# A change to a kernel

A Trainium2 kernel in raw Bass. Each change is traced through the code before it is run; then its result is given, and at the end why.

## The inputs

From the reference program:

~~~python
D_MODEL = 2048
BATCH = 1
SEQ = 256
DEPTH = 1
DEC_BATCH = 8
DEC_SEQ = 8
PAST_LEN = 2048
PAGE_SIZE = 128
D_MIX = 2 * D_MODEL
D_SSM = D_MIX // 2
D_CONV = D_MIX - D_SSM
SSD_HEAD_DIM = 64
SSD_HEADS = D_SSM // SSD_HEAD_DIM
SSD_GROUPS = 4
SSD_REP = SSD_HEADS // SSD_GROUPS
SSD_STATE = 128
SSD_CONV_W = 4
SSD_CHUNK = 128
D_XBC = D_SSM + 2 * SSD_GROUPS * SSD_STATE
CONF_CONV_W = 31
D_FF = 4 * D_MODEL
Z_END = D_SSM
XBC_END = Z_END + D_XBC
DT_END = XBC_END + SSD_HEADS
N_IN = DT_END + 2 * D_CONV
EPS = 1e-6
kernel_name = "hymba_ssd_conformer_sandwich_decoder_step"
_drawn_inputs = setup_inputs
def setup_inputs(seed: int = 0) -> dict:
    key = jax.random.key(seed)
    ks = jax.random.split(key, 24)
    nrm = lambda k, s, sc: jax.random.normal(k, s, jnp.float32) * sc
    dt0 = jnp.exp(jax.random.uniform(ks[8], (DEPTH, SSD_HEADS), jnp.float32) * (math.log(0.1) - math.log(0.001)) + math.log(0.001))
    dt_bias = dt0 + jnp.log(-jnp.expm1(-dt0))
    a_log = jnp.log(jax.random.uniform(ks[9], (DEPTH, SSD_HEADS), jnp.float32, 1.0, 16.0))
    return {
        "x_prompt": nrm(ks[0], (BATCH, SEQ, D_MODEL), 1.0),
        "x_sample": nrm(ks[1], (DEC_BATCH, DEC_SEQ, D_MODEL), 1.0),
        "state_ssm": nrm(ks[2], (DEPTH, DEC_BATCH, SSD_HEADS, SSD_HEAD_DIM, SSD_STATE), 0.3),
        "state_ssd_conv": nrm(ks[3], (DEPTH, DEC_BATCH, SSD_CONV_W - 1, D_XBC), 1.0),
        "state_conformer_conv": nrm(ks[4], (DEPTH, DEC_BATCH, CONF_CONV_W - 1, D_CONV), 0.5),
        "w_in": nrm(ks[5], (DEPTH, D_MODEL, N_IN), D_MODEL ** -0.5),
        "ssd_conv_w": nrm(ks[6], (DEPTH, SSD_CONV_W, D_XBC), SSD_CONV_W ** -0.5),
        "ssd_conv_b": nrm(ks[7], (DEPTH, D_XBC), 0.02),
        "dt_bias": dt_bias,
        "a_log": a_log,
        "d_skip": 1.0 + nrm(ks[10], (DEPTH, SSD_HEADS), 0.1),
        "ssd_norm_w": 1.0 + nrm(ks[11], (DEPTH, D_SSM), 0.05),
        "conf_conv_w": nrm(ks[12], (DEPTH, CONF_CONV_W, D_CONV), CONF_CONV_W ** -0.5),
        "conf_conv_b": nrm(ks[13], (DEPTH, D_CONV), 0.02),
        "conf_norm_w": 1.0 + nrm(ks[14], (DEPTH, D_CONV), 0.05),
        "conf_norm_b": nrm(ks[15], (DEPTH, D_CONV), 0.02),
        "w_out": nrm(ks[16], (DEPTH, D_MIX, D_MODEL), D_MIX ** -0.5),
        "norm_pre_mix": 1.0 + nrm(ks[17], (DEPTH, D_MODEL), 0.05),
        "norm_post_mix": 1.0 + nrm(ks[18], (DEPTH, D_MODEL), 0.05),
        "norm_pre_mlp": 1.0 + nrm(ks[19], (DEPTH, D_MODEL), 0.05),
        "norm_post_mlp": 1.0 + nrm(ks[20], (DEPTH, D_MODEL), 0.05),
        "w_up": nrm(ks[21], (DEPTH, D_MODEL, D_FF), D_MODEL ** -0.5),
        "w_down": nrm(ks[22], (DEPTH, D_FF, D_MODEL), D_FF ** -0.5),
    }
def setup_inputs(seed=0):
    import zlib
    import numpy as np
    out = dict(_drawn_inputs(seed))
    spreads = {}
    factors = {'conf_conv_b': 3.335, 'conf_norm_b': 6.93}
    for name, (base, spread) in spreads.items():
        noise = np.random.default_rng([zlib.crc32(name.encode()), seed]).standard_normal(out[name].shape)
        drawn = base * np.exp(spread * noise) if base else spread * noise
        out[name] = __import__('jax').numpy.asarray(drawn.astype(out[name].dtype))
    for name, factor in factors.items():
        out[name] = (out[name] * factor).astype(out[name].dtype)
    return out
~~~

## The kernel

This version passes the check below. Parts that the changes do not touch are left out, as marked.

~~~python
from contextlib import ExitStack
import numpy as np
import concourse.bass as bass
from concourse import mybir
F32 = mybir.dt.float32
F32R = mybir.dt.float32r
BF16 = mybir.dt.bfloat16
ALU = mybir.AluOpType
ACT = mybir.ActivationFunctionType
ds = bass.ds
P = 128
D = 2048
NT = D // P
SEQ = 256
NB, DS = 8, 8
TOK = SEQ + NB * DS
HEADS, HD, GROUPS, STATE = 32, 64, 4, 128
D_XBC = D + 2 * GROUPS * STATE
NX = D_XBC // P
TAPS, XTAPS = 31, 4
HALO, XHALO = TAPS - 1, XTAPS - 1
D_FF = 4 * D
COL_Z, COL_XBC, COL_DT, COL_GLU = 0, D, D + D_XBC, D + D_XBC + HEADS
# ... lines 24 to 33 left out
R_CONV, R_CB, R_NW, R_NB, R_SSD, R_PREMIX, R_POSTMIX, R_PREMLP, R_POSTMLP, R_XW, R_XB, R_DSKIP = (
    1, 32, 33, 34, 35, 36, 37, 38, 39, 40, 44, 0)
NROW = 45
Q_DT, Q_GLU, Q_XBC, Q_Z, Q_WC, Q_WS, Q_MLP = 0, 1, 17, 29, 37, 45, 53
# ... lines 38 to 42 left out
class Steps:
    def __init__(self, sem):
        self.sem, self.at, self.made = sem, 0, 0
    def inc(self, ins):
        ins.then_inc(self.sem, 1)
        self.at = self.at + 1
        self.made += 1
        return self.at
    def enter(self, i, first, per):
        self.top, self.per, self.first = self.at, per, first
        self.at = (i - first) * per + self.top
        self.made = 0
    def leave(self, turns):
        assert self.made == self.per, (self.made, self.per)
        self.at = self.top + turns * self.per
def build(nc, x_prompt, x_sample, state_ssm, state_ssd_conv, state_conf, w_in, ssd_conv_w, ssd_conv_b,
# ... lines 59 to 61 left out
    with ExitStack() as ctx:
        def sem(name):
            return ctx.enter_context(nc.semaphore(name))
# ... lines 65 to 67 left out
        def place(name, shape, dt=F32, at=None):
            size = int(np.prod(shape[1:])) * (2 if dt == BF16 else 4)
            size = -(-size // 32) * 8
            off = cursor[0] if at is None else at
            if at is None:
                cursor[0] += size
            assert off + size <= 53200, (name, off, size)
            return nc.alloc_sbuf_tensor_at(name, shape, dt, offset=base + 4 * off)
        a_off = 0
        ahi = place("ahi", [P, NT, TOK], F32R)
        alo = place("alo", [P, NT, TOK], F32R)
        raw = place("raw", [P, 4, 4, 256])
        whi = place("whi", [P, 4, 4, 256], F32R)
        wlo = place("wlo", [P, 4, 4, 256], F32R)
# ... lines 82 to 86 left out
        xn = place("xn", [P, 3, D], at=ar)
        xt0 = place("xt0", [P, NT, TOK], at=ar + 6144)
        cst = place("cst", [4 * HALO, 2, D], at=ar + 11264)
        sst = place("sst", [NB * XHALO, D_XBC], at=ar + 15360)
        prow = place("prow", [NROW, D], at=ar + 18432)
        prow2 = place("prow2", [XTAPS + 1, D_XBC - D], at=ar + 20480)
# ... lines 93 to 109 left out
        par = place("par", [P, NT, NROW])
        sw = place("sw", [P, NX, XTAPS + 1])
        ident = place("ident", [P, P])
        identb = place("identb", [P, P], BF16)
        ones = place("ones", [P, P])
# ... lines 115 to 124 left out
        rb = place("rb", [P, TOK])
# ... lines 126 to 136 left out
        msum = place("msum", [P, TOK])
        own = cursor[0]
        sqb = place("sqb", [P, 4, TOK])
# ... lines 140 to 145 stand in the diff
        hb = place("hb", [HEADS, 3, TOK], BF16, at=ar + 18432 + 9 * TOK)
        wgt = place("wgt", [P, 2, TOK], at=sm)
        h0 = place("h0", [P, 2, NB, P], at=sm + 640)
# ... lines 149 to 159 left out
        ps = ctx.enter_context(nc.psum_tensor("ps", [P, 8, 512], F32))
        raw_ready = [sem(f"raw_ready{s}") for s in range(4)]
        hi_done, weights_used = sem("hi_done"), sem("weights_used")
        lo_done = [sem(f"lo_done{s}") for s in range(4)]
        ahi_done, act_ready = sem("ahi_done"), sem("act_ready")
        read_act, read_dve = sem("read_act"), sem("read_dve")
        pool_turn, act_turn = sem("pool_turn"), sem("act_turn")
# ... lines 167 to 172 stand in the diff
        par_trans, par_copied, par_done = sem("par_trans"), sem("par_copied"), sem("par_done")
        rooted = sem("rooted")
        ss_done, diag_done, rb_mm, rb_done = sem("ss_done"), sem("diag_done"), sem("rb_mm"), sem("rb_done")
        cst_trans, cst_done, sst_trans, sst_done = (
            sem("cst_trans"), sem("cst_done"), sem("sst_trans"), sem("sst_done"))
        xt_stored, halo_zero = sem("xt_stored"), sem("halo_zero")
        dt_act, dt_dve, dt_trans, dt_ready = sem("dt_act"), sem("dt_dve"), sem("dt_trans"), sem("dt_ready")
# ... lines 180 to 210 left out
        in_k, ssd_k, conf_k, up_k = rows(w_in2, 0), rows(w_out2, 0), rows(w_out2, D), rows(w_up2, 0)
# ... lines 212 to 216 left out
        def v_sample1(t, lo, hi):
            return vx[:, t, PEXT:VLEN].rearrange("p (b j) -> p b j", b=NB)[:, :, lo:hi]
# ... lines 219 to 228 left out
        def _(sp):
            for c in range(2):
                sp.dma_start(xn[:, c, :], x_prompt[0, c * P:(c + 1) * P, :]).then_inc(x_in[c], 16)
            sp.dma_start(xn[0:NB * DS, 2, :], x_sample.rearrange("b s d -> (b s) d")).then_inc(x_in[2], 16)
            def load(src, pair, kq, width=256):
# ... lines 234 to 246 stand in the diff
            with sp.Fori(0, 4) as i:
                body(in_k, Q_Z, (COL_Z + 512 * i, COL_Z + 512 * i + 256), i)
            with sp.Fori(0, 4) as i:
                body(conf_k, Q_WC, (512 * i, 512 * i + 256), i)
            with sp.Fori(0, 4) as i:
                body(ssd_k, Q_WS, (512 * i, 512 * i + 256), i)
            with sp.Fori(0, 4) as q:
# ... lines 254 to 261 left out
        def _(pool):
# ... lines 263 to 289 left out
            for m, one in ((sel, 1.0), (nsel, -1.0)):
                for part in range(3):
                    v = st.inc(pool.affine_select(out=m[:], in_=m[:], compare_op=ALU.not_equal, fill=one,
                                                  base=-HEADS * part, pattern=[[-1, HEADS]],
                                                  channel_multiplier=1))
                    pool.wait_ge(pool_step, v)
            v = st.inc(pool.affine_select(out=blk[:], in_=blk[:], compare_op=ALU.is_ge, fill=0.0, base=-64,
                                          pattern=[[-DS, NB]], channel_multiplier=1))
# ... lines 298 to 303 stand in the diff
            pool.dma_start(sst[:], state_ssd_conv[0].rearrange("b j d -> (b j) d")).then_inc(sst_in, 16)
            pool.dma_start(dcol[:, 0:1], dt_bias.rearrange("o h -> h o")).then_inc(dcol_in, 16)
            pool.dma_start(dcol[:, 1:2], a_log.rearrange("o h -> h o")).then_inc(dcol_in, 16)
            pool.dma_start(s_cc[0, :, 0:HALO - DS, :], state_conf[0, :, DS:HALO, :]).then_inc(old_rows, 16)
            pool.memset(xe[:, :, :, 0:XHALO], 0.0)
            pool.memset(msum[:], 0.0)
            pool.wait_ge(x_trans, NT)
            pool.wait_ge(xt_stored, 16)
            pool.memset(vx[:, :, 0:HALO], 0.0).then_inc(halo_zero, 1)
# ... lines 313 to 323 left out
            def store_v(i):
                pool.wait_ge(vtok_ready, i + 1)
                pool.dma_start(p_cc[0, 0, :, ds(256 * i, 256)], vtok[0:HALO, :]).then_inc(vout, 16)
                pool.dma_start(s_cc[0, :, HALO - DS:HALO, ds(256 * i, 256)], vtok[HALO:VNEW, :]
                               ).then_inc(vout, 16)
            def sum_tile(j):
# ... lines 330 to 333 left out
                st.inc(pool.tensor_tensor(seqs(msum[:, SEQ:TOK]), seqs(msum[:, SEQ:TOK]),
                                          v_sample1(j, 0, DS), ALU.add))
            def split(pair0, i, c):
                pair, kq = pair0 + 2 * i + (c + 2) // 4, (c + 2) % 4
                pool.wait_ge(hi_done, 4 * pair + kq + 1)
                pool.tensor_tensor(wlo[:, kq, :, :], raw[:, kq, :, :], whi[:, kq, :, :].bitcast(F32),
# ... lines 340 to 346 stand in the diff
                split(Q_GLU, i, 6)
                split(Q_GLU, i, 7)
                gather_v(i)
# ... lines 350 to 359 stand in the diff
                    pool.wait_ge(xwt_done, i)
                plain()
# ... lines 362 to 420 left out
            pool.wait_ge(act_ready, 2 * NT)
# ... lines 422 to 433 left out
            pool.dma_start(xr[:], xt_dram.rearrange("p (t n) -> p t n", t=NT)).then_inc(xr_in, 16)
# ... lines 435 to 474 left out
        def _(act):
            def root(out, mean_square):
                act.activation(out, mean_square, ACT.Sqrt, bias=eps[:, 0:1]).then_inc(rooted, 1)
            def expect_root():
                act.activation(eps[0:1, 1:2], eps[0:1, 0:1], ACT.Sqrt)
            def split(pair, kq, width=256):
                act.wait_ge(raw_ready[kq], 16 * (pair + 1))
                if not (isinstance(pair, int) and pair == 0):
                    act.wait_ge(weights_used, 4 * pair + kq - 3)
# ... lines 484 to 489 stand in the diff
                         (R_POSTMLP, norm_post_mlp)):
                act.dma_start(prow[r:r + 1, :], w).then_inc(par_in, 16)
            act.dma_start(prow[R_XW:R_XW + XTAPS, :], ssd_conv_w[0, :, 0:D]).then_inc(par_in, 16)
            act.dma_start(prow[R_XB:R_XB + 1, :], ssd_conv_b[:, 0:D]).then_inc(par_in, 16)
            act.dma_start(dsk[:], d_skip).then_inc(dsk_in, 16)
# ... lines 495 to 500 stand in the diff
                act.wait_ge(x_in[c], 16)
                if c:
                    act.wait_ge(ss_done, c)
# ... lines 504 to 537 stand in the diff
                    act.wait_ge(cst_trans, t + 1)
                    act.activation(v_sample1(t, 0, HALO), ps[:, 6 + t % 2, 0:NB * HALO].rearrange(
                        "p (b j) -> p b j", b=NB), ACT.Copy).then_inc(cst_done, 1)
            def xconv_states(h):
                act.wait_ge(sst_trans, h + 1)
                act.activation(xs[:, 12 * h:12 * h + 12, :], ps[:, 5, 0:288].rearrange("p (t r) -> p t r", t=12),
# ... lines 544 to 550 stand in the diff
                if c == 1:
                    act.wait_ge(dt_dve, 1)
                    act.activation(hw[:, 1, :], hw[:, 2, :], ACT.Exp, scale=-1.0)
                    act.activation(dcol[:, 1:2], dcol[:, 1:2], ACT.Exp).then_inc(dt_act, 1)
                if c == 3:
                    act.wait_ge(dt_dve, 2)
                    act.activation(hw[:, 6, :], hw[:, 5, :], ACT.Exp)
                    act.activation(hw[:, 7, :], hw[:, 4, :], ACT.Exp).then_inc(dt_act, 1)
                if c == 7:
                    act.wait_ge(dt_trans, 1)
# ... lines 561 to 567 stand in the diff
            def v_rows(i):
                act.wait_ge(vt_done, i + 1)
                if not (isinstance(i, int) and i == 0):
                    act.wait_ge(vout, 32 * i)
                act.activation(vtok[:], ps[0:VNEW, 5, 0:256], ACT.Copy).then_inc(vtok_ready, 1)
            def conv_begin(j):
                act.wait_ge(conv_turn, j + 1)
                k = TAPS - 1
                w, b = par[:, j, R_CONV + k:R_CONV + k + 1], par[:, j, R_CB:R_CB + 1]
                act.activation(vacc()[:, 0:SEQ], vx[:, j, k:k + SEQ], ACT.Identity, scale=w, bias=b)
# ... lines 578 to 600 stand in the diff
                if not (isinstance(i, int) and i == 0):
                    act.wait_ge(xconv_done, r - 1)
                    act.wait_ge(xw_ready, r - 1)
                buf = xe[:, p, :, XPEXT:XLEN].rearrange("p n (b j) -> p n b j", b=NB)
                act.activation(buf[:, :, :, 0:XHALO],
                               xs[:, ds(4 * i + 2 * p, 2), :].rearrange("p n (b j) -> p n b j", b=NB), ACT.Copy)
                act.activation(xe[:, p, :, XHALO:XPEXT], ps[:, 2 * p:2 * p + 2, 0:SEQ], ACT.Copy)
                act.activation(buf[:, :, :, XHALO:XSEXT],
                               ps[:, 2 * p:2 * p + 2, SEQ:TOK].rearrange("p n (b j) -> p n b j", b=NB),
                               ACT.Copy).then_inc(read_act, 1)
                act.wait_ge(read_act, 8 + 2 * i + p + 1)
                for n in range(2):
                    t = 4 * i + 2 * p + n
                    last = act.activation(xacc(n)[:, 0:XLEN - XHALO], xe[:, p, n, XHALO:XLEN], ACT.Identity,
                                          scale=sw[:, t, XTAPS - 1:XTAPS], bias=sw[:, t, XTAPS:XTAPS + 1])
# ... lines 616 to 624 left out
            def x_rows(i):
# ... lines 626 to 628 left out
                act.activation(xtok[:], ps[0:XNEW, 5, :], ACT.Copy).then_inc(xtok_ready, 1)
            def xbc(i):
                first = isinstance(i, int) and i == 0
# ... lines 632 to 651 left out
            def z_silu(i, p):
                act.wait_ge(weights_used, 4 * (Q_Z + 2 * i + p) + 4)
# ... lines 654 to 678 left out
            for c in range(8):
                ahead(Q_Z, 3, c)
                if c == 0:
                    act.wait_ge(mean_mm, 1)
                    act.activation(rb[:], ps[:, 4, 0:TOK], ACT.Copy).then_inc(mean_done, 1)
# ... lines 684 to 718 left out
            def wc(i, final=False):
                for j in range(4):
                    T = 4 * i + j
                    first = isinstance(i, int) and i == 0 and j == 0
# ... lines 723 to 775 left out
            for t in range(NT):
                act.wait_ge(gn_done, t // 4 + 1)
                act.wait_ge(weights_used, 4 * Q_WS)
                act.activation(ahi[:, t, :], zg[:, t, :], ACT.Copy, scale=par[:, t, R_SSD:R_SSD + 1]
                               ).then_inc(ahi_done, 1)
# ... lines 781 to 786 left out
            for t in range(NT):
                act.wait_ge(x1_done, t + 1)
                act.activation(ahi[:, t, :], mix[:, t, :], ACT.Copy, scale=par[:, t, R_PREMLP:R_PREMLP + 1]
                               ).then_inc(ahi_done, 1)
            act.wait_ge(hout_out, 16 * NT)
            act.wait_ge(pst_out, 16 * NT)
            def up(q, i, start=False):
                for c in range(8):
# ... lines 795 to 798 left out
                    if c % 4 == 3:
# ... lines 800 to 804 left out
                        act.activation(hhi[:, ds(4 * i + 2 * p, 2), :], hs[:], ACT.Copy).then_inc(hhi_done, 1)
            def down(q, i, last=False):
                for c in range(8):
                    if not (last and c >= 6):
                        ahead(q_down(q), i, c)
                    if c % 4 == 3 and isinstance(q, int) and q == 0:
                        p = c // 4
                        act.wait_ge(weights_used, 4 * (q_down(q) + 2 * i + p) + 4)
# ... lines 813 to 832 left out
            for g in range(4):
# ... lines 834 to 839 left out
                col = slice(512 * g, 512 * g + 512)
# ... lines 841 to 844 left out
            act.wait_ge(xt_stored, 16)
# ... lines 846 to 849 left out
        def _(dve):
            st = Steps(dve_step)
            def split(pair, kq, width=256):
                dve.wait_ge(hi_done, 4 * pair + kq + 1)
                dve.tensor_tensor(wlo[:, kq, :, 0:width], raw[:, kq, :, 0:width],
                                  whi[:, kq, :, 0:width].bitcast(F32), ALU.subtract).then_inc(lo_done[kq], 1)
            def ahead(pair0, i, c, shared=False):
                if shared and c:
# ... lines 858 to 894 stand in the diff
            def row(r):
                return hw[:, r, :]
            def dt_part(c):
                if c == 0:
                    dve.wait_ge(dt_act, 1)
                    chain(dve.scalar_tensor_tensor(out=row(A), in0=row(X), scalar=-1.0, in1=row(X),
                                                   op0=ALU.mult, op1=ALU.max))
# ... lines 902 to 907 left out
                if c == 1:
                    dve.wait_ge(dt_act, 2)
# ... lines 910 to 934 left out
                if c == 4:
                    dve.wait_ge(dt_act, 3)
# ... lines 937 to 953 left out
            def make_v(i):
                dve.wait_ge(weights_used, 4 * (Q_GLU + 2 * i + 1) + 4)
                dve.wait_ge(read_act, i + 1)
                dve.tensor_tensor(v_prompt(2 * i, 2, HALO, PEXT), ps[:, 2:4, 0:SEQ], sg[:, :, 0:SEQ], ALU.mult)
                for n in range(2):
                    last = dve.tensor_tensor(v_sample1(2 * i + n, HALO, SEXT), seqs(ps[:, 2 + n, SEQ:TOK]),
                                             seqs(sg[:, n, SEQ:TOK]), ALU.mult)
                last.then_inc(read_dve, 1)
                dve.wait_ge(read_dve, i + 1)
            CUTS = [30, 30, 26, 22, 18, 13, 9, 4, 0]
            part_at = [0] * 2
            def conv(j, c):
                if c == 0:
                    return
                if c == 1:
                    dve.wait_ge(conv_begun, j + 1)
                acc = (vacc()[:, 0:SEQ], seqs(vacc()[:, SEQ:TOK]))
                for k in range(CUTS[c] - 1, CUTS[c + 1] - 1, -1):
                    src = (vx[:, j, k:k + SEQ], v_sample1(j, k, k + DS))
                    for s in range(2):
                        if k < TAPS - 2:
                            dve.wait_ge(dve_step, part_at[s])
                        ins = dve.scalar_tensor_tensor(
                            out=acc[s] if k else src[s], in0=src[s], scalar=par[:, j, R_CONV + k:R_CONV + k + 1],
                            in1=acc[s], op0=ALU.mult, op1=ALU.add)
                        if k == 0 and s == 1:
                            ins.then_inc(conv_turn, 1)
                        else:
                            part_at[s] = st.inc(ins)
            CONV_STEPS = 2 * (TAPS - 1) - 1
# ... lines 984 to 1003 stand in the diff
                for k in range(XTAPS - 2, -1, -1):
                    for n in range(2):
                        t = 4 * i + 2 * p + n
                        acc = xacc(n)[:, 0:XLEN - XHALO]
                        if k < XTAPS - 2:
# ... lines 1009 to 1061 left out
            dve.reciprocal(rb[:], rb[:]).then_inc(var_root, 1)
# ... lines 1063 to 1065 left out
            for gg in range(4):
                if gg == 0:
                    dve.wait_ge(weights_used, 4 * Q_WC)
# ... lines 1069 to 1071 left out
                dve.tensor_copy(ahi[:, t:t + 4, SEQ:TOK].rearrange("p n (b j) -> p n b j", b=NB),
                                v_sample(t, 4, 0, DS)).then_inc(ahi_done, 4)
                dve.wait_ge(ahi_done, NT + 4 * gg + 4)
                dve.tensor_tensor(alo[:, t:t + 4, 0:SEQ], v_prompt(t, 4, 0, SEQ),
                                  ahi[:, t:t + 4, 0:SEQ].bitcast(F32), ALU.subtract)
                dve.tensor_tensor(alo[:, t:t + 4, SEQ:TOK].rearrange("p n (b j) -> p n b j", b=NB),
                                  v_sample(t, 4, 0, DS),
                                  ahi[:, t:t + 4, SEQ:TOK].bitcast(F32).rearrange("p n (b j) -> p n b j", b=NB),
                                  ALU.subtract).then_inc(act_ready, 4)
            xt3 = ps[:, 4, 0:384].rearrange("p (c h d) -> p c h d", c=3, h=2)
            def wc(i):
                for j in range(4):
                    T = 4 * i + j
                    first = isinstance(i, int) and i == 0 and j == 0
# ... lines 1086 to 1114 left out
                    for b in range(NB):
                        col = P + DS * b + DS - 1
# ... lines 1117 to 1169 left out
            for g in range(4):
                if g:
                    dve.wait_ge(x1_done, 4 * g)
                dve.tensor_tensor(t4[:], mix[:, 4 * g:4 * g + 4, :], rb[:].unsqueeze(1).to_broadcast([P, 4, TOK]),
                                  ALU.mult).then_inc(t4_done, 1)
                dve.wait_ge(t4_done, g + 1)
                for n in range(4):
                    t = 4 * g + n
                    dve.scalar_tensor_tensor(out=mix[:, t, :], in0=t4[:, n, :],
                                             scalar=par[:, t, R_POSTMIX:R_POSTMIX + 1], in1=xr[:, t, :],
                                             op0=ALU.mult, op1=ALU.add).then_inc(x1_done, 1)
                for n in range(4):
                    t = 4 * g + n
                    dve.wait_ge(ahi_done, 3 * NT + t + 1)
                    dve.scalar_tensor_tensor(out=alo[:, t, :], in0=mix[:, t, :],
                                             scalar=par[:, t, R_PREMLP:R_PREMLP + 1],
                                             in1=ahi[:, t, :].bitcast(F32), op0=ALU.mult, op1=ALU.subtract
                                             ).then_inc(act_ready, 1)
            dve.wait_ge(pst_out, 16 * NT)
            rbb = rb2[:].unsqueeze(1).to_broadcast([P, 2, TOK])
            def up(q, i, start=False):
                for c in range(8):
# ... lines 1192 to 1197 left out
                    if c % 4 == 3:
                        p = c // 4
                        n = 8 * q + 2 * i + p
                        dve.wait_ge(weights_used, 4 * (q_up(q) + 2 * i + p) + 4)
                        dve.scalar_tensor_tensor(out=rh[:], in0=gemm_bank(p), scalar=0.0, in1=rbb,
                                                 op0=ALU.max, op1=ALU.mult).then_inc(rh_done, 1)
# ... lines 1204 to 1207 left out
            def down(q, i, last=False):
                for c in range(8):
                    if not (last and c >= 6):
                        ahead(q_down(q), i, c)
                    if c % 4 == 3 and not (isinstance(q, int) and q == 0):
                        p = c // 4
                        dve.wait_ge(weights_used, 4 * (q_down(q) + 2 * i + p) + 4)
# ... lines 1215 to 1235 left out
            dve.reciprocal(rb[:], rb[:]).then_inc(rms_done, 1)
            dve.wait_ge(rms_done, 3)
            dve.wait_ge(read_dve, 40)
            for g in range(4):
                dve.wait_ge(x1_done, NT + 4 * g)
                dve.tensor_tensor(t4[:], ya[:, 4 * g:4 * g + 4, :], rb[:].unsqueeze(1).to_broadcast([P, 4, TOK]),
                                  ALU.mult).then_inc(t4_done, 1)
                dve.wait_ge(t4_done, 4 + g + 1)
                for n in range(4):
                    t = 4 * g + n
                    dve.scalar_tensor_tensor(out=mix[:, t, :], in0=t4[:, n, :],
                                             scalar=par[:, t, R_POSTMLP:R_POSTMLP + 1], in1=mix[:, t, :],
                                             op0=ALU.mult, op1=ALU.add).then_inc(x1_done, 1)
        @block.tensor
        def _(pe):
            def granule(pair, kq, bank, hi, lo, tiles=2):
                pe.wait_ge(lo_done[kq], pair + 1)
                for n in range(tiles):
                    out = ps[:, bank + n, 0:TOK]
                    for k in range(4):
                        kk = 4 * kq + k
                        wh, wl = whi[:, kq, k, n * P:(n + 1) * P], wlo[:, kq, k, n * P:(n + 1) * P]
                        pe.matmul(out, wh, hi[:, kk, :], start=(kk == 0), stop=False)
                        pe.matmul(out, wh, lo[:, kk, :], start=False, stop=False)
# ... lines 1260 to 1267 stand in the diff
            for t in range(8):
# ... lines 1269 to 1292 stand in the diff
                for t in range(2 * batch, 2 * batch + 2):
                    if t >= 2:
                        pe.wait_ge(cst_done, t - 1)
                    for h in range(2):
                        last = pe.transpose(ps[:, 6 + t % 2, h * 120:h * 120 + 120], cst[:, h, t * P:(t + 1) * P],
                                            ident[0:120, 0:120])
                    last.then_inc(cst_trans, 1)
            def turn_xconv_states(h):
                pe.wait_ge(sst_in, 16)
                if h:
                    pe.wait_ge(sst_done, h)
                for t in range(12):
# ... lines 1305 to 1314 stand in the diff
                    last = pe.transpose(ps[:, 4, c * 96:(c + 1) * 96], hst[:, off:off + P], ident[0:96, 0:96])
                last.then_inc(dt_trans, 1)
            def turn_v(i):
                pe.wait_ge(vst_ready, i + 1)
                if isinstance(i, int) and i == 0:
                    pe.wait_ge(sst_done, 2)
                else:
                    pe.wait_ge(vtok_ready, i)
                for n in range(2):
# ... lines 1324 to 1351 stand in the diff
                    pe.wait_ge(vtok_ready, 8)
                else:
                    pe.wait_ge(xtok_ready, i)
                for p in range(2):
                    for n in range(2):
                        last = pe.transpose(ps[0:XNEW, 5, (2 * p + n) * P:(2 * p + n + 1) * P], xw[:, p, n, :],
                                            ident[:])
                last.then_inc(xwt_done, 1)
            def xbc(i):
                first = isinstance(i, int) and i == 0
# ... lines 1362 to 1395 left out
            def scan_front(i, j):
                T = 4 * i + j
                first = isinstance(i, int) and i == 0 and j == 0
# ... lines 1399 to 1447 left out
            def scan_back(i, j):
                T = 4 * i + j
                first = isinstance(i, int) and i == 0 and j == 0
# ... lines 1451 to 1478 left out
            def wc(i):
                first = isinstance(i, int) and i == 0
# ... lines 1481 to 1584 left out
~~~

## The check

Each version is built for the chip and then run in the instruction-level simulator with its race detector on. The run must end, and the outputs must be finite and agree with the reference within bounds. A version can fail by a data race, a semaphore race, a deadlock, NaN or inf, wrong values, a read of memory that it has not written, or a refusal by the build. The simulator fills memory that was never written with NaN and refuses most reads of bytes that still belong to an earlier tile.

## Change 1, to the kernel above

~~~diff
--- before.py
+++ after.py
@@ -140,6 +140,8 @@
         t1 = place("t1", [P, 2, TOK], at=own)
         ss = place("ss", [P, 4], at=own + 640)
         diag = place("diag", [P, 3, P], at=own + 648)
+        pmx = place("pmx", [P, NT], at=own + 1032)
+        prow0 = place("prow0", [1, D], at=2 * NT * TOK + 4096 * 2 + 2048)
         dsk = place("dsk", [1, HEADS], at=sm)
         hw = place("hw", [HEADS, 8, TOK], at=ar + 18432)
         hst = place("hst", [96, TOK], at=ar + 18432 + 8 * TOK)
@@ -167,6 +169,7 @@
         dve_step, pool_step = sem("dve_step"), sem("pool_step")
         x_in = [sem(f"x_in{c}") for c in range(3)]
         dsk_in, dsk_done = sem("dsk_in"), sem("dsk_done")
+        pmx_in, pmx_trans, pmx_done = sem("pmx_in"), sem("pmx_trans"), sem("pmx_done")
         par_in, cst_in, sst_in, dcol_in = sem("par_in"), sem("cst_in"), sem("sst_in"), sem("dcol_in")
         consts = sem("consts")
         x_trans, x_copied, t1_done = sem("x_trans"), sem("x_copied"), sem("t1_done")
@@ -234,13 +237,18 @@
                 if not (isinstance(pair, int) and pair == 0):
                     sp.wait_ge(lo_done[kq], pair)
                 sp.dma_start(raw[:, kq, :, 0:width], src).then_inc(raw_ready[kq], 16)
-            for kq in range(4):
-                load(in_k[:, 4 * kq:4 * kq + 4, COL_DT:COL_DT + P], Q_DT, kq, P)
+            for s in range(12):
+                kq, m = s // 3, s % 3
+                col, width = ((COL_DT, P), (COL_GLU + D, 256), (COL_GLU, 256))[m]
+                if s >= 4:
+                    sp.wait_ge(lo_done[s % 4], s // 4)
+                sp.dma_start(raw[:, s % 4, :, 0:width], in_k[:, 4 * kq:4 * kq + 4, col:col + width]
+                             ).then_inc(raw_ready[s % 4], 16)
             def body(mat, pair0, cols, i):
                 for p in range(2):
                     for kq in range(4):
                         load(mat[:, 4 * kq:4 * kq + 4, ds(cols[p] , 256)], pair0 + 2 * i + p, kq)
-            with sp.Fori(0, 8) as i:
+            with sp.Fori(1, 8) as i:
                 body(in_k, Q_GLU, (COL_GLU + D + 256 * i, COL_GLU + 256 * i), i)
             with sp.Fori(0, 6) as i:
                 body(in_k, Q_XBC, (COL_XBC + 512 * i, COL_XBC + 512 * i + 256), i)
@@ -298,6 +306,7 @@
             pool.wait_ge(pool_step, v)
             pool.affine_select(out=blk[:], in_=blk[:], compare_op=ALU.is_ge, fill=0.0, base=64 + DS - 1,
                                pattern=[[DS, NB]], channel_multiplier=-1).then_inc(consts, 1)
+            pool.wait_ge(x_in[2], 16)
             for h in range(2):
                 pool.dma_start(cst[:, h, :], state_conf[0, 4 * h:4 * h + 4].rearrange("b j d -> (b j) d")
                                ).then_inc(cst_in, 16)
@@ -340,7 +349,7 @@
                                    ALU.subtract).then_inc(lo_done[kq], 1)
             def glu(i):
                 first = isinstance(i, int) and i == 0
-                for c in range(1, 6):
+                for c in range(6 if first else 1, 6):
                     split(Q_GLU, i, c)
                 if not first:
                     store_v(i - 1)
@@ -350,10 +359,11 @@
                 if not first:
                     sum_tile(i - 1)
             glu(0)
-            with pool.Fori(1, 8) as i:
-                st.enter(i, 1, 1)
+            glu(1)
+            with pool.Fori(2, 8) as i:
+                st.enter(i, 2, 1)
                 glu(i)
-                st.leave(7)
+                st.leave(6)
             def gather_x(i, p):
                 pool.wait_ge(read_act, 8 + 2 * i + p + 1)
                 if p == 0 and not (isinstance(i, int) and i == 0):
@@ -484,6 +494,7 @@
                 act.activation(whi[:, kq, :, 0:width], raw[:, kq, :, 0:width], ACT.Copy).then_inc(hi_done, 1)
             def ahead(pair0, i, c):
                 split(pair0 + 2 * i + (c + 2) // 4, (c + 2) % 4)
+            act.dma_start(prow0[:], norm_pre_mix).then_inc(pmx_in, 16)
             act.dma_start(prow[R_CONV:R_CONV + TAPS, :], conf_conv_w[0]).then_inc(par_in, 16)
             for r, w in ((R_CB, conf_conv_b), (R_NW, conf_norm_w), (R_NB, conf_norm_b), (R_SSD, ssd_norm_w),
                          (R_PREMIX, norm_pre_mix), (R_POSTMIX, norm_post_mix), (R_PREMLP, norm_pre_mlp),
@@ -495,6 +506,9 @@
             act.dma_start(prow2[0:XTAPS, :], ssd_conv_w[0, :, D:D_XBC]).then_inc(par_in, 16)
             act.dma_start(prow2[XTAPS:XTAPS + 1, :], ssd_conv_b[:, D:D_XBC]).then_inc(par_in, 16)
             act.wait_ge(consts, 3)
+            expect_root()
+            act.wait_ge(pmx_trans, 1)
+            act.activation(pmx[:], ps[:, 4, 480:480 + NT], ACT.Copy).then_inc(pmx_done, 1)
             for c in range(3):
                 n = P if c < 2 else NB * DS
                 junk = xt0[0:n, :, :].rearrange("p a b -> p (a b)")[:, 0:D]
@@ -504,34 +518,29 @@
                 act.activation(junk, xn[0:n, c, :], ACT.Square, accum_out=ss[0:n, c:c + 1]).then_inc(ss_done, 1)
             act.wait_ge(ss_done, 3)
             act.activation(ss[:, 0:3], ss[:, 0:3], ACT.Sqrt, bias=eps[:, 0:1], scale=1.0 / D).then_inc(rooted, 1)
-            act.wait_ge(par_trans, 1)
-            act.activation(par[:, 0:8, :], ps[:, 5, 0:8 * NROW].rearrange("p (t r) -> p t r", t=8), ACT.Copy)
-            act.activation(par[:, 8:16, :], ps[:, 6, 0:8 * NROW].rearrange("p (t r) -> p t r", t=8), ACT.Copy)
-            act.activation(sw[:, NT:NX, :], ps[:, 6, 360:400].rearrange("p (t r) -> p t r", t=8), ACT.Copy
-                           ).then_inc(par_copied, 1)
-            act.wait_ge(par_copied, 1)
-            act.activation(sw[:, 0:NT, :], par[:, :, R_XW:R_XB + 1], ACT.Copy).then_inc(par_done, 1)
+            def keep_x(t):
+                act.wait_ge(x_trans, t + 1)
+                act.activation(xt0[:, t, :], ps[:, 5 + t % 3, 0:TOK], ACT.Copy).then_inc(x_copied, 1)
+            def first_split(s):
+                split(s // 4, s % 4, P if s % 3 == 0 else 256)
+            for t in range(2):
+                keep_x(t)
             act.wait_ge(rb_mm, 1)
             act.activation(rb[:], ps[:, 4, 0:TOK], ACT.Copy).then_inc(rb_done, 1)
-            split(Q_DT, 0, P)
-            split(Q_DT, 1, P)
-            act.wait_ge(par_done, 1)
-            def keep_x(t):
-                act.wait_ge(x_trans, t + 1)
-                act.activation(xt0[:, t, :], ps[:, t % 4, 0:TOK], ACT.Copy).then_inc(x_copied, 1)
-            keep_x(0)
-            for t in range(NT):
-                if t + 1 < NT:
-                    keep_x(t + 1)
-                act.wait_ge(t1_done, t + 1)
-                act.activation(ahi[:, t, :], t1[:, t % 2, :], ACT.Copy, scale=par[:, t, R_PREMIX:R_PREMIX + 1]
-                               ).then_inc(ahi_done, 1)
-            act.wait_ge(x_copied, NT)
-            act.dma_start(xt_dram.rearrange("p (t n) -> p t n", t=NT), xt0[:]).then_inc(xt_stored, 16)
-            split(Q_DT, 2, P)
-            split(Q_DT, 3, P)
-            split(Q_GLU, 0)
-            split(Q_GLU, 1)
+            act.wait_ge(pmx_done, 1)
+            for g in range(4):
+                for t in range(4 * g, 4 * g + 4):
+                    for u in ((t,) if t % 4 == 0 and t else ()) + ((t + 1,) if t % 4 < 3 else ()):
+                        if u >= 2:
+                            keep_x(u)
+                    act.wait_ge(t1_done, t + 1)
+                    act.activation(ahi[:, t, :], t1[:, t % 2, :], ACT.Copy, scale=pmx[:, t:t + 1]
+                                   ).then_inc(ahi_done, 1)
+                if g == 3:
+                    act.wait_ge(x_copied, NT)
+                    act.dma_start(xt_dram.rearrange("p (t n) -> p t n", t=NT), xt0[:]).then_inc(xt_stored, 16)
+                for m in range(3):
+                    first_split(3 * g + m)
             def conv_states(batch):
                 act.wait_ge(xt_stored, 16)
                 for t in range(2 * batch, 2 * batch + 2):
@@ -544,7 +553,7 @@
                                ACT.Copy).then_inc(sst_done, 1)
             def dt_part(c):
                 if c == 0:
-                    act.wait_ge(weights_used, 4)
+                    act.wait_ge(weights_used, 10)
                     act.wait_ge(dcol_in, 32)
                     act.activation(hw[:, 0, :], ps[0:HEADS, 4, 0:TOK], ACT.Identity, bias=dcol[:, 0:1]
                                    ).then_inc(dt_act, 1)
@@ -561,7 +570,7 @@
                     act.activation(tcol[:], ps[:, 4, 0:288].rearrange("p (c r) -> p c r", c=3), ACT.Copy
                                    ).then_inc(dt_ready, 1)
             def sigmoid(i):
-                act.wait_ge(weights_used, 4 * (Q_GLU + 2 * i) + 4)
+                act.wait_ge(weights_used, 11 if isinstance(i, int) and i == 0 else 4 * (Q_GLU + 2 * i) + 4)
                 if not (isinstance(i, int) and i == 0):
                     act.wait_ge(read_dve, i)
                 act.activation(sg[:], gemm_bank(0), ACT.Sigmoid).then_inc(read_act, 1)
@@ -578,23 +587,38 @@
                 act.activation(seqs(vacc()[:, SEQ:TOK]), v_sample1(j, k, k + DS), ACT.Identity, scale=w,
                                bias=b).then_inc(conv_begun, 1)
             def glu(i):
+                second = isinstance(i, int) and i == 1
                 for c in range(8):
                     ahead(Q_GLU, i, c)
-                    if c == 0 and not (isinstance(i, int) and i == 0):
+                    if c == 0:
                         act.wait_ge(read_dve, i)
                         conv_begin(i - 1)
-                    if isinstance(i, int) and i == 0:
-                        dt_part(c)
+                    if second:
                         conv_states(c)
                         if c in (2, 4):
                             xconv_states(c // 2 - 1)
                     if c == 3:
                         sigmoid(i)
-                    if c == 5 and not (isinstance(i, int) and i == 0):
+                    if c == (7 if second else 5):
                         v_rows(i - 1)
-            glu(0)
-            with act.Fori(1, 8) as i:
+            ahead(Q_GLU, 0, 6)
+            ahead(Q_GLU, 0, 7)
+            dt_part(0)
+            dt_part(1)
+            sigmoid(0)
+            act.wait_ge(par_trans, 1)
+            act.activation(par[:, 0:8, :], ps[:, 5, 0:8 * NROW].rearrange("p (t r) -> p t r", t=8), ACT.Copy)
+            act.activation(par[:, 8:16, :], ps[:, 6, 0:8 * NROW].rearrange("p (t r) -> p t r", t=8), ACT.Copy)
+            act.activation(sw[:, NT:NX, :], ps[:, 6, 360:400].rearrange("p (t r) -> p t r", t=8), ACT.Copy
+                           ).then_inc(par_copied, 1)
+            act.wait_ge(par_copied, 1)
+            act.activation(sw[:, 0:NT, :], par[:, :, R_XW:R_XB + 1], ACT.Copy).then_inc(par_done, 1)
+            dt_part(3)
+            act.wait_ge(par_done, 1)
+            glu(1)
+            with act.Fori(2, 8) as i:
                 glu(i)
+            dt_part(7)
             def xbc_evac(i, p):
                 r = 2 * i + p
                 act.wait_ge(weights_used, 4 * (Q_XBC + r) + 4)
@@ -858,37 +882,34 @@
                     return
                 split(pair0 + 2 * i + (c + 2) // 4, (c + 2) % 4)
             dve.sem_inc(conv_turn, 1)
-            dve.wait_ge(dsk_in, 16)
-            dve.tensor_copy(prow[R_DSKIP:R_DSKIP + 1, :].rearrange("a (h p) -> a h p", p=HD),
-                            dsk[:].unsqueeze(2).to_broadcast([1, HEADS, HD])).then_inc(dsk_done, 1)
             dve.wait_ge(rooted, 1)
             dve.wait_ge(consts, 3)
             dve.wait_ge(dve_step, st.inc(dve.reciprocal(ss[:, 0:3], ss[:, 0:3])))
             for c in range(3):
                 last = dve.tensor_scalar(diag[:, c, :], ident[:], ss[:, c:c + 1], None, ALU.mult)
             last.then_inc(diag_done, 1)
-            split(Q_DT, 0, P)
-            split(Q_DT, 1, P)
             def in_lo(t):
                 dve.wait_ge(ahi_done, t + 1)
-                dve.scalar_tensor_tensor(out=alo[:, t, :], in0=t1[:, t % 2, :],
-                                         scalar=par[:, t, R_PREMIX:R_PREMIX + 1],
+                dve.scalar_tensor_tensor(out=alo[:, t, :], in0=t1[:, t % 2, :], scalar=pmx[:, t:t + 1],
                                          in1=ahi[:, t, :].bitcast(F32), op0=ALU.mult, op1=ALU.subtract
                                          ).then_inc(act_ready, 1)
             dve.wait_ge(rb_done, 1)
-            dve.wait_ge(par_done, 1)
-            for t in range(NT):
-                dve.wait_ge(x_copied, t + 1)
-                if t >= 2:
-                    dve.wait_ge(act_ready, t - 1)
-                dve.tensor_tensor(t1[:, t % 2, :], ps[:, t % 4, 0:TOK], rb[:], ALU.mult).then_inc(t1_done, 1)
-                if t:
-                    in_lo(t - 1)
-            in_lo(NT - 1)
-            split(Q_DT, 2, P)
-            split(Q_DT, 3, P)
-            split(Q_GLU, 0)
-            split(Q_GLU, 1)
+            dve.wait_ge(pmx_done, 1)
+            for g in range(4):
+                for t in range(4 * g, 4 * g + 4):
+                    dve.wait_ge(x_copied, t + 1)
+                    if t >= 2:
+                        dve.wait_ge(act_ready, t - 1)
+                    dve.tensor_tensor(t1[:, t % 2, :], ps[:, 5 + t % 3, 0:TOK], rb[:], ALU.mult
+                                      ).then_inc(t1_done, 1)
+                    if t % 4:
+                        in_lo(t - 1)
+                in_lo(4 * g + 3)
+                for m in range(3):
+                    split((3 * g + m) // 4, (3 * g + m) % 4, P if m == 0 else 256)
+            dve.wait_ge(dsk_in, 16)
+            dve.tensor_copy(prow[R_DSKIP:R_DSKIP + 1, :].rearrange("a (h p) -> a h p", p=HD),
+                            dsk[:].unsqueeze(2).to_broadcast([1, HEADS, HD])).then_inc(dsk_done, 1)
             def chain(ins):
                 dve.wait_ge(dve_step, st.inc(ins))
             X, E, A, S2, CUM, DL, DTE, ECUM = range(8)
@@ -984,20 +1005,23 @@
             def glu(i):
                 for c in range(8):
                     ahead(Q_GLU, i, c, shared=True)
-                    if isinstance(i, int) and i == 0:
-                        dt_part(c)
-                        if c == 7:
-                            dve.wait_ge(halo_zero, 1)
-                            dve.wait_ge(cst_done, NT)
-                    else:
-                        conv(i - 1, c)
+                    conv(i - 1, c)
                     if c == 7:
                         make_v(i)
-            glu(0)
-            with dve.Fori(1, 8) as i:
-                st.enter(i, 1, CONV_STEPS)
+            for c in range(3):
+                dt_part(c)
+            make_v(0)
+            for c in range(3, 7):
+                dt_part(c)
+            dve.wait_ge(par_done, 1)
+            dve.wait_ge(halo_zero, 1)
+            dve.wait_ge(cst_done, 2)
+            glu(1)
+            dve.wait_ge(cst_done, NT)
+            with dve.Fori(2, 8) as i:
+                st.enter(i, 2, CONV_STEPS)
                 glu(i)
-                st.leave(7)
+                st.leave(6)
             def xconv(i, p):
                 dve.wait_ge(xacc_begun, 2 * i + p + 1)
                 last_at = [0] * 2
@@ -1260,8 +1284,53 @@
                         last = pe.matmul(out, wl, hi[:, kk, :], start=False, stop=(kk == NT - 1))
                 last.then_inc(weights_used, 1)
             pe.wait_ge(consts, 3)
+            pe.wait_ge(pmx_in, 16)
+            for t in range(NT):
+                last = pe.transpose(ps[:, 4, 480 + t:481 + t], prow0[:, t * P:(t + 1) * P], ident[0:1, 0:1])
+            last.then_inc(pmx_trans, 1)
+            for c in range(3):
+                pe.wait_ge(x_in[c], 16)
+            def turn_x(t):
+                if t >= 3:
+                    pe.wait_ge(x_copied, t - 2)
+                    pe.wait_ge(t1_done, t - 2)
+                b = 5 + t % 3
+                pe.transpose(ps[:, b, 0:P], xn[:, 0, t * P:(t + 1) * P], ident[:])
+                pe.transpose(ps[:, b, P:SEQ], xn[:, 1, t * P:(t + 1) * P], ident[:])
+                pe.transpose(ps[:, b, SEQ:TOK], xn[0:64, 2, t * P:(t + 1) * P], ident[0:64, 0:64]
+                             ).then_inc(x_trans, 1)
+            for t in range(3):
+                turn_x(t)
+            pe.wait_ge(diag_done, 1)
+            pe.matmul(ps[:, 4, 0:P], ones[:], diag[:, 0, :], start=True, stop=True)
+            pe.matmul(ps[:, 4, P:SEQ], ones[:], diag[:, 1, :], start=True, stop=True)
+            pe.matmul(ps[:, 4, SEQ:TOK], ones[:], diag[:, 2, 0:64], start=True, stop=True).then_inc(rb_mm, 1)
+            def first_piece(s):
+                kq, m, slot = s // 3, s % 3, s % 4
+                bank, tiles = ((4, 1), (0, 2), (2, 2))[m]
+                pe.wait_ge(lo_done[slot], s // 4 + 1)
+                for n in range(tiles):
+                    out = ps[:, bank + n, 0:TOK]
+                    for k in range(4):
+                        kk = 4 * kq + k
+                        wh, wl = whi[:, slot, k, n * P:(n + 1) * P], wlo[:, slot, k, n * P:(n + 1) * P]
+                        pe.matmul(out, wh, ahi[:, kk, :], start=(kk == 0), stop=False)
+                        pe.matmul(out, wh, alo[:, kk, :], start=False, stop=False)
+                        last = pe.matmul(out, wl, ahi[:, kk, :], start=False, stop=(kk == NT - 1))
+                last.then_inc(weights_used, 1)
+            for t in range(3, 8):
+                turn_x(t)
+            pe.wait_ge(rb_done, 1)
+            for kq in range(4):
+                pe.wait_ge(act_ready, 4 * kq + 4)
+                for m in range(3):
+                    first_piece(3 * kq + m)
+                if kq < 2:
+                    for t in range(8 + 4 * kq, 12 + 4 * kq):
+                        turn_x(t)
             pe.wait_ge(par_in, 16 * 13)
             pe.wait_ge(dsk_done, 1)
+            pe.wait_ge(x_copied, NT)
             for t in range(NT):
                 pe.transpose(ps[:, 5 + t // 8, (t % 8) * NROW:(t % 8 + 1) * NROW], prow[:, t * P:(t + 1) * P],
                              ident[0:NROW, 0:NROW])
@@ -1269,24 +1338,6 @@
                 last = pe.transpose(ps[:, 6, 360 + 5 * t:365 + 5 * t], prow2[:, t * P:(t + 1) * P],
                                     ident[0:XTAPS + 1, 0:XTAPS + 1])
             last.then_inc(par_trans, 1)
-            for c in range(3):
-                pe.wait_ge(x_in[c], 16)
-            def turn_x(t):
-                if t >= 4:
-                    pe.wait_ge(x_copied, t - 3)
-                    pe.wait_ge(t1_done, t - 3)
-                pe.transpose(ps[:, t % 4, 0:P], xn[:, 0, t * P:(t + 1) * P], ident[:])
-                pe.transpose(ps[:, t % 4, P:SEQ], xn[:, 1, t * P:(t + 1) * P], ident[:])
-                pe.transpose(ps[:, t % 4, SEQ:TOK], xn[0:64, 2, t * P:(t + 1) * P], ident[0:64, 0:64]
-                             ).then_inc(x_trans, 1)
-            for t in range(4):
-                turn_x(t)
-            pe.wait_ge(diag_done, 1)
-            pe.matmul(ps[:, 4, 0:P], ones[:], diag[:, 0, :], start=True, stop=True)
-            pe.matmul(ps[:, 4, P:SEQ], ones[:], diag[:, 1, :], start=True, stop=True)
-            pe.matmul(ps[:, 4, SEQ:TOK], ones[:], diag[:, 2, 0:64], start=True, stop=True).then_inc(rb_mm, 1)
-            for t in range(4, NT):
-                turn_x(t)
             def turn_conv_states(batch):
                 pe.wait_ge(par_done, 1)
                 pe.wait_ge(cst_in, 32)
@@ -1305,10 +1356,6 @@
                     last = pe.transpose(ps[:, 5, t * 24:t * 24 + 24], sst[:, (12 * h + t) * P:(12 * h + t + 1) * P],
                                         ident[0:24, 0:24])
                 last.then_inc(sst_trans, 1)
-            pe.wait_ge(rb_done, 1)
-            for kq in range(4):
-                pe.wait_ge(act_ready, 4 * kq + 4)
-                granule(Q_DT, kq, 4, ahi, alo, tiles=1)
             def turn_dt():
                 pe.wait_ge(dt_dve, 3)
                 for c, off in enumerate((0, P, TOK - P)):
@@ -1324,28 +1371,25 @@
                     last = pe.transpose(ps[0:VNEW, 5, n * P:(n + 1) * P], vst[:, n, :], ident[:])
                 last.then_inc(vt_done, 1)
             def glu(i):
-                first = isinstance(i, int) and i == 0
+                second = isinstance(i, int) and i == 1
                 for p in range(2):
-                    if first:
-                        pe.wait_ge(x_copied, NT)
-                    elif p == 0:
+                    if p == 0:
                         pe.wait_ge(read_act, i)
                     else:
                         pe.wait_ge(read_dve, i)
                     for kq in range(4):
                         granule(Q_GLU + 2 * i + p, kq, 2 * p, ahi, alo)
                         c = 4 * p + kq
-                        if first:
+                        if second:
                             turn_conv_states(c)
-                        if first and c in (2, 4):
-                            turn_xconv_states(c // 2 - 1)
-                        if first and c == 6:
-                            turn_dt()
-                        if not first and p == 1 and kq == 0:
+                            if c in (2, 4):
+                                turn_xconv_states(c // 2 - 1)
+                        if c == (6 if second else 4):
                             turn_v(i - 1)
-            glu(0)
-            with pe.Fori(1, 8) as i:
+            glu(1)
+            with pe.Fori(2, 8) as i:
                 glu(i)
+            turn_dt()
             def turn_xw(i):
                 pe.wait_ge(xw_ready, 2 * i + 2)
                 if isinstance(i, int) and i == 0:
~~~

### Trace

1. Hunks in order.
- Placement: `pmx` at `own + 1032`; `prow0` at word 20480.
- Semaphores `pmx_in`, `pmx_trans`, `pmx_done` are added.
- SP: twelve loads, slot `s % 4`, piece `kq, m = s // 3, s % 3`; the GLU loop starts at 1.
- Pool: wait on `x_in[2]`; `glu(0)` drops splits 1 to 5; `glu(1)` is peeled.
- ACT prologue: DMA of `prow0`, copy to `pmx`, `keep_x` on banks 5 to 7, splits grouped by four tiles.
- ACT `dt_part(0)` waits 10 and `sigmoid(0)` waits 11. The par copies move after `dt_part(0)`, `dt_part(1)`, `sigmoid(0)`. State turns move to `glu(1)`, `dt_part(7)` to after the loop.
- DVE: the `dsk` copy moves after the prologue; dt parts and `make_v(0)` come before `wait_ge(par_done, 1)`.
- PE: `pmx` transposes in bank 4, `turn_x` in banks 5 to 7, `first_piece` in banks 4, 0-1 and 2-3, then the par transposes.

2. Space of the new names. `diag` ends at 648 + 384 = 1032, so `pmx` takes 1032 to 1048, inside the 1280 words of `sqb`. `ahi` and `alo` take 10240 words, raw ends at 14336, whi at 18432, wlo at 22528. `prow0` at 20480 to 22528 is wlo slots 2 and 3 on partition 0. Can a split write them early? DVE reaches split 2 only after `dve.wait_ge(pmx_done, 1)`, which follows `pmx_trans`. Closed.

3. `pmx` operands. PE waits `pmx_in` 16, then makes 16 transposes of [1,128] with `ident[0:1, 0:1]`, giving [128,1] fp32 at columns 480 to 495 of bank 4. ACT waits `pmx_trans` before reading. The later rb matmuls in bank 4 wait `diag_done`, which follows `rooted`, behind the copy on ACT's strict FIFO. DVE and ACT use `pmx` as a scalar; DVE waits `pmx_done`, and so does ACT. Closed.

4. Slot counts. SP load s waits `lo_done[s % 4] >= s // 4`. `first_split(s)` waits `raw_ready` 16*(s//4+1) and, from s = 4, `weights_used` s - 3, the release of piece s - 4. PE piece s waits `lo_done[slot]` s//4 + 1. At s = 11: raw 48, weights_used 8, lo_done 3. Twelve pieces equal pairs 0 to 2, so pair 3 starts with `lo_done` 3 and `raw_ready` 64. DVE's last prologue increment on slot 0 precedes Pool's first: Pool waits `hi_done` 13, whose ACT split waits the raw load, which waits `lo_done[0]` 3. No semaphore race here.

5. Can the prologue deadlock? `turn_x(7)` waits `x_copied` 5 and `t1_done` 5. DVE reaches tile 4 after splits 0, 1, 2, which need no `weights_used`. `turn_x(11)` waits `t1_done` 9; DVE reaches tile 8 after splits 3, 4, 5, which need `weights_used` 2, and PE made pieces 0 to 2 before `turn_x(8)`. `turn_x(15)` needs `t1_done` 13, behind split 8, `weights_used` 5; pieces 3 to 5 precede `turn_x(12)`. Splits 9 to 11 need 6, 7, 8, delivered by pieces 5 to 7. It moves.

6. PSUM. The three interleaved groups use banks 4, 0-1 and 2-3, so no `start=True` clears another group's bits; the Trainium skill's PSUM page makes the zero region one bank. Does DVE still read bank 5 or 6 when par transposes write there? `x_copied` NT alone does not say, but piece 9 waits `act_ready` 16, after `t1` of tile 15. Closed.

7. Early readers. Count 10 is reached by piece 9 (kq 3, m 0, the DT group), 11 by piece 10 (banks 0-1), and `make_v(0)` waits 12. The values are right.

8. What does early `dt_part(0)` write? Its line is `act.activation(hw[:, 0, :], ps[0:HEADS, 4, 0:TOK], ...)`. `hw` is placed `at=ar + 18432`, partitions 0 to 31, 8*320 = 2560 words. `prow` is placed `at=ar + 18432`, 45 partitions, 2048 words, and `prow2` follows at `ar + 20480`. So `hw[:, 0, :]` is exactly columns 0 to 319 of parameter rows 0 to 31: `R_DSKIP` and conformer taps 0 to 30.

9. Is `prow` dead by then? Its reader is now PE's `pe.transpose(ps[:, 5 + t // 8, ...], prow[:, t * P:(t + 1) * P], ...)`, issued after all twelve pieces and after `par_in`, `dsk_done` and `x_copied`. ACT's write waits only `weights_used` 10 and `dcol_in` 32. Piece 9 raises the count to 10 with pieces 10 and 11 still ahead of the transposes. ACT's `act.wait_ge(par_trans, 1)` comes after `dt_part(0)`, `dt_part(1)` and `sigmoid(0)`. Before the change the par copies stood ahead of `dt_part(0)` on ACT, and that order went away with the moved block. No other printed wait orders write and read.

10. More pairs of the same kind. DVE writes `prow[R_DSKIP:...]` after its last split, and ACT's `hw` partition 0 write has no wait on `dsk_done`. The 13 parameter DMAs into `prow` are not waited for by ACT either. DVE's `dt_part(0)` to `dt_part(6)` write `hw` rows before `dve.wait_ge(par_done, 1)`; row 2 (`A`) lies at 640 to 959, tiles 5 to 7 of `prow`. Could the lines left out between the placements rebind `ar`? The printed `hst` and `hb` keep the same `ar + 18432` form; nothing printed rebinds it.

11. Remaining places. `make_v(0)` writes only the first two tiles of `vx`; `vx`'s placement is left out. `turn_v(0)` waits `sst_done` 2, which ACT supplies in `glu(1)` at c = 2 and 4 before its `v_rows(0)` at c = 7. DVE's `cst_done` 2 covers tile 0 for `conv(0)`. No second fault appears.

12. Weighing. Counts, banks and progress hold up. The fault is the `hw` overlay on `prow`: ACT's write is unordered with PE's read, with DVE's dsk write and with the parameter DMAs. Finite wrong taps would follow as well, but the unordered accesses are met first. Forecast: a data race in SBUF.

Verdict before the run: it fails with a data race (chance of passing: 5 in 100).

### Result

The version failed with a data race.

~~~text
RaceCondition: Single-core race (core 0)
WRITE(hw_113) without proper synchronization with prior op WRITE(prow_61) that updates par_in to 16, but this WRITE only waited on par_in >= 0. The prior op is SDMA packets on HWDGE queue of Activation (qActDynamicHW) engines 0 (#1 on engine 0).
Prior Instruction I-1333 : ACT DMACopy out=[dt.float32@prow_61_set+2048:[[2048, 31], [1, 2048]]] in=[dt.float32@in_conf_conv_w_set:[[2048, 31], [1, 2048]]] queue=qActDynamicHW mode=Copy oob_is_err=True cce_op=AluOpType.bypass single_packet=False ant_dge_precooked=True  update:S[par_in]+=16
Current Instruction I-1470 : ACT Activation wait:S[dcol_in]>=32 out=[dt.float32@hw_113_set:[[2560, 32], [1, 320]]] in=[dt.float32@ps_set+2048:[[4096, 32], [1, 320]], dt.float32@dcol_95_set:[[2, 32], [1, 1]], 1, 0] func=ActivationFunctionType.Identity  update:S[dt_act]++1
~~~

## Trying a fix

Steps 8 to 10 found this: I-1470 is `dt_part(0)` writing `hw_113`, and I-1333 is the tap DMA into `prow_61`, with `par_in` unwaited on ACT. The write needs `par_trans`, behind PE's waits for `par_in` and `dsk_done`, so that existing wait moves up.

~~~diff
--- before.py
+++ after.py
@@ -604,8 +604,8 @@
             ahead(Q_GLU, 0, 6)
             ahead(Q_GLU, 0, 7)
+            act.wait_ge(par_trans, 1)
             dt_part(0)
             dt_part(1)
             sigmoid(0)
-            act.wait_ge(par_trans, 1)
             act.activation(par[:, 0:8, :], ps[:, 5, 0:8 * NROW].rearrange("p (t r) -> p t r", t=8), ACT.Copy)
             act.activation(par[:, 8:16, :], ps[:, 6, 0:8 * NROW].rearrange("p (t r) -> p t r", t=8), ACT.Copy)
~~~

`par_trans` follows PE's last parameter transpose, hence the DMAs and the `dsk` copy; DVE's `hw` writes follow through `dt_act`. No cycle appears: the transposes need `x_copied`, the twelve pieces and `dsk_done`, and none waits for `dt_part(0)`. No count changes. The remaining risk is another overlay among the left-out placements, such as `vx`, `sg` or `vst`, now that `make_v(0)` runs before `halo_zero`. Passing is likely. Chance of passing: 77 in 100.

The patched version failed with a data race.

~~~text
PsumBankConflict: PSUM bank conflict (core 0): Activation WRITE(ps) and the earlier PE WRITE(ps) both use PSUM bank 6, partitions 0-31, and nothing orders them: the earlier instruction is PE instruction #357 and engine Activation is only synchronized with PE instructions through #331. Two engines may not access one 2048-byte PSUM bank within the same 32-partition quadrant at the same time, reads included and whether or not their bytes overlap (here partitions 0-127 on PE and 0-127 on Activation): the bank is one single-ported RAM per partition and the hardware does not arbitrate. On trn2 the NEFF runs to completion and NRT reports TRAINIUM_NC_ERROR_TYPE_PSUM_COLLISION (NRT_EXEC_COMPLETED_WITH_ERR, code 1004), a colliding read can return corrupted data and a colliding Activation or DVE write is mostly dropped; measured for every pairing of a PE write, an Activation read or write and a DVE read or write in one block, clean across quadrants and across banks. Order the two with a semaphore wait, or put them on different banks. (neuron-cc's scheduler fences such pairs, in a pass concourse
~~~

### A second try, on top of the first

The `hw_113` race is gone, and a fault it hid now shows. Without waits, PE instructions through `par_trans` number 16 + 48 + 3 + 240 + 24 = 331. The first GLU granule takes 24 more, and two state transposes of tile 0 into bank 6 end at #357. ACT reaches `cst_trans` only in `conv_states(0)`; `conv_begin(0)` comes before it. Thus the ACT write is likely through `vacc()`, whose definition is left out, placed in bank 6. Change 1 moved state turns from `glu(0)` into `glu(1)`, beside the running `conv(0)`. A wait alone would let transposes overwrite its accumulator between batches, so the turns must leave bank 6. Bank 7 has no other printed user in `glu(1)`; one bank requires each turn to await the preceding copy. The message is cut.

~~~diff
--- before.py
+++ after.py
@@ -546,5 +546,5 @@
                 for t in range(2 * batch, 2 * batch + 2):
                     act.wait_ge(cst_trans, t + 1)
-                    act.activation(v_sample1(t, 0, HALO), ps[:, 6 + t % 2, 0:NB * HALO].rearrange(
+                    act.activation(v_sample1(t, 0, HALO), ps[:, 7, 0:NB * HALO].rearrange(
                         "p (b j) -> p b j", b=NB), ACT.Copy).then_inc(cst_done, 1)
             def xconv_states(h):
@@ -1343,8 +1343,8 @@
                 pe.wait_ge(cst_in, 32)
                 for t in range(2 * batch, 2 * batch + 2):
-                    if t >= 2:
-                        pe.wait_ge(cst_done, t - 1)
+                    if t:
+                        pe.wait_ge(cst_done, t)
                     for h in range(2):
-                        last = pe.transpose(ps[:, 6 + t % 2, h * 120:h * 120 + 120], cst[:, h, t * P:(t + 1) * P],
+                        last = pe.transpose(ps[:, 7, h * 120:h * 120 + 120], cst[:, h, t * P:(t + 1) * P],
                                             ident[0:120, 0:120])
                     last.then_inc(cst_trans, 1)
~~~

Bank 6 is left to the accumulator, and tile t's transposes wait for `cst_done` t, so ACT has read bank 7 first. ACT copies each tile in order and needs only the preceding `cst_trans`, so no cycle appears; counts are unchanged. Earlier bank 7 readers end before `act_ready` 16. The risk is a left-out user of bank 7 or a further overlay in `vx`, `vst` or `sg`. Passing is likelier than not. Chance of passing: 73 in 100.

The patched version passed the check.

The run confirms that the two patches together pass; it was not run on a chip. They cure both faults. That `vacc()` lies in bank 6 was a guess at a left-out line. "needs only the preceding `cst_trans`" is false: `conv_states` also waits `xt_stored`. Given up are `sigmoid(0)` and the early dt parts ahead of the parameter transposes, and the alternation of two banks in the state turns. No other printed place needs mending.

## Why change 1 failed

Tensors whose bytes overlap are one memory: a write through one must be ordered after every earlier load, write and read of those bytes through the other. That rule comes from message and code; the DMA page of the Trainium skill adds that only the full completion semaphore means the data has landed. Earlier, `act.wait_ge(par_trans, 1)` stood ahead of `dt_part(0)`, and PE raises `par_trans` only after `par_in` 208 and `dsk_done`.

The second rule is the PSUM page's: two engines may not use one bank and quadrant at the same time, whichever bytes they touch. Earlier the state turns ran in `glu(0)`, and ACT called `conv_begin` from `glu(1)` on, behind its own waits for every `cst_trans`, so they never met.

A chip would be harmed by the first fault: the transposes stand after pieces 10 and 11, so ACT can overwrite the parameter rows before PE reads them, giving wrong conformer taps (not run). In the reported pair itself a late landing is less likely, but nothing excludes it.

The trace in hindsight. The forecast was right. Steps 8 and 9 decided it; the pair that the message names is in step 10. That step miscounts: "The 13 parameter DMAs into `prow`" is false. Thirteen DMAs raise `par_in`, but 11 write `prow` (one for the taps, eight in the loop, two for `R_XW` and `R_XB`) and 2 write `prow2`. Step 10 also lists DVE's `dt_part(4)` to `dt_part(6)`, which is too wide: `dt_part(4)` waits `dt_act` 3, and ACT raises that count in `dt_part(3)`, behind `act.wait_ge(par_trans, 1)`. The result settles step 10's doubt about a rebound `ar`: the two tensors do overlap.

The second run refutes "No second fault appears" in step 11 and, in step 12, that banks "hold up". Step 6 checked banks 5 and 6 for the parameter transposes but not for the state turns now beside `conv(0)`. Step 11 rests partly on `vx`'s left-out placement; in the version that passes `make_v(0)` waits for `sigmoid(0)`, which now stands behind `par_trans`, so that run does not test its earlier place.

To carry over. When a block holding a semaphore wait moves behind other work on the same engine, check every write now ahead of it against tensors whose bytes it overlaps, including their loading DMAs and any reader that has also moved later. When work moves into another loop turn, check its PSUM banks against everything that already runs in that turn.
